# A change to a kernel

A Trainium2 kernel in raw Bass. Each change is traced through the code before it is run; then its result is given, and at the end why.

## The inputs

From the reference program:

~~~python
D_MODEL = 1024
BATCH = 1
SEQ = 1024
DEPTH = 1
CHUNK = 64
S5_WIDTH = 512
S5_GROUP = 16
S5_GROUPS = S5_WIDTH // S5_GROUP
S5_STATE = 64
CONV_WIDTH = 512
CONV_K = 3
ATTN_HEADS = 8
HEAD_DIM = 64
ATTN_WIDTH = ATTN_HEADS * HEAD_DIM
Q_BLOCK = 128
N_BRANCH = 3
MIX_WIDTH = S5_WIDTH + CONV_WIDTH + ATTN_WIDTH
D_FF = 4 * D_MODEL
IN_WIDTH = S5_WIDTH + 3 * CONV_WIDTH + 3 * ATTN_WIDTH + ATTN_HEADS + N_BRANCH * D_MODEL
EPS = 1e-6
NEG_INF = -1e30
ATTN_HEADS_PER_GROUP = 8
DILATED_GROUPS = ((128, 1), (512, 4), (2048, 16))
N_DIL = len(DILATED_GROUPS)
ATTN_WIDTH_2 = ATTN_HEADS_PER_GROUP * HEAD_DIM
ROPE_DIM = HEAD_DIM // 4
ROPE_THETA = 500000.0
BLK = 128
SGU_CHUNK = 128
SGU_GROUPS = 8
SGU_WIDTH = D_MODEL // 2
SGU_GROUP_DIM = SGU_WIDTH // SGU_GROUPS
D_FF_2 = -(-8 * D_MODEL // (3 * 256)) * 256
QKV_COLS = 3 * N_DIL * ATTN_WIDTH_2
IN_COLS = QKV_COLS + 2 * SGU_WIDTH + 2 * D_MODEL
_drawn_inputs = setup_inputs
def setup_inputs(seed=0):
    out = dict(first_inputs(seed))
    for name, value in second_inputs(seed + 1).items():
        if name != "x":
            out[name + "_2"] = value
    return out
def setup_inputs(seed=0):
    import zlib
    import numpy as np
    out = dict(_drawn_inputs(seed))
    spreads = {}
    factors = {'b_gate': 8.0,
     's5_a_re': 64.0,
     's5_a_im': 112.008,
     's5_log_dt': 111.328,
     's5_b_re': 200.0,
     's5_b_im': 200.0,
     's5_c_re': 200.0,
     's5_c_im': 200.0,
     'norm1_g_2': 8.0,
     'sgu_ln_g_2': 61.824,
     'sgu_ln_b_2': 57.939,
     'b_spatial_2': 2.683,
     'norm2_g_2': 25.042,
     'final_g_2': 23.98}
    for name, (base, spread) in spreads.items():
        noise = np.random.default_rng([zlib.crc32(name.encode()), seed]).standard_normal(out[name].shape)
        drawn = base * np.exp(spread * noise) if base else spread * noise
        out[name] = __import__('jax').numpy.asarray(drawn.astype(out[name].dtype))
    for name, factor in factors.items():
        out[name] = (out[name] * factor).astype(out[name].dtype)
    return out
~~~

## The kernel

This version passes the check below. Parts that the changes do not touch are left out, as marked.

~~~python
from contextlib import ExitStack
import concourse.bass as bass
from concourse import mybir
F32 = mybir.dt.float32
F32R = mybir.dt.float32r
I32 = mybir.dt.int32
ALU = mybir.AluOpType
ACT = mybir.ActivationFunctionType
AX = mybir.AxisListType.X
P = 128
L = 1024
D = 1024
KT = D // P
HALF = 512
EPS = 1e-6
# ... lines 16 to 19 left out
DFF = 4 * D
O_U, O_X, O_B, O_C = 0, 512, 1024, 1536
O_Q, O_K, O_V, O_F, O_G = 2048, 2560, 3072, 3584, 3592
DFF2 = 2816
NDIL = 3
O2_QKV, O2_U, O2_V, O2_GA, O2_GB = 0, 4608, 5120, 5632, 6656
SC, NC = 8, 128
GB = 8
V_NORM = 0
V_BG = 7 * KT
# ... lines 30 to 46 left out
    def __init__(self, sem):
        self.sem, self.n = sem, 0
    def take(self, n):
        base = self.n
        self.n += n
        return base
def hybrid_kernel(nc, A, out, upto=99):
    ctx = ExitStack()
    with ctx:
        def sb(name, shape, dt=F32, at=ctx):
            return at.enter_context(nc.sbuf_tensor(name, shape, dt))
        def sig(name):
            return Signal(ctx.enter_context(nc.semaphore(name)))
        ps = ctx.enter_context(nc.psum_tensor("ps", [P, 8, HALF], F32))
        scratch = {n: nc.dram_tensor(n, s, F32).ap() for n, s in (
            ("x_keep", [P, KT, L]), ("y_keep", [3, P, 4, L]), ("dil_keep", [NDIL, L, HEADS, HD + 2]))}
# ... lines 63 to 67 left out
        ones = cst[:, 4 * P:5 * P]
# ... lines 69 to 74 left out
        rstd = sb("rstd", [P, L])
        bf = sb("bf", [P, 1])
        raw = [sb(f"raw{j}", [P, UNIT]) for j in range(2)]
# ... lines 78 to 83 stand in the diff
            at = ExitStack()
            made = [sb(n, s, d, at) for n, s, d in items]
            at.close()
            return made
# ... lines 88 to 106 left out
        at_big = ExitStack()
        big = sb("big", [P, KT, L], F32, at_big)
# ... lines 109 to 117 stand in the diff
        at_big.close()
        (COSR, SINR, Q2, K2, V2, rt, rp, PB2, PT2, OS, mx2) = phase([
# ... lines 120 to 134 left out
        s_hi, s_lo, s_begun = sig("unit_hi_ready"), sig("unit_lo_ready"), sig("unit_begun")
        pe_a, pe_b = sig("pe_tile_a"), sig("pe_tile_b")
        dve_a, dve_b, act_a, act_b = sig("dve_took_a"), sig("dve_took_b"), sig("act_took_a"), sig("act_took_b")
        dv, ac, po, pe_s = sig("dve_step"), sig("act_step"), sig("pool_step"), sig("pe_step")
        d_in, d_in2 = sig("loaded"), sig("loaded_more")
        d_out, d_out_pool = sig("stored"), sig("stored_by_gpsimd")
        d_const, d_vec = sig("constants_loaded"), sig("vectors_loaded")
        def unit_no(c, i=None, per=2):
            return c, i, per
        def upto_unit(u, off):
            c, i, per = u
            return c + off if i is None else per * i + (c + off)
        def load_unit(sp, u, src, shape):
            c, i, per = u
            if c >= 2:
# ... lines 150 to 158 stand in the diff
            if c >= 2:
                act.wait_ge(s_begun.sem, upto_unit(u, 0))
            nc.scalar.activation(whi[c % 2][:, :], raw[c % 2][:, :], ACT.Copy).then_inc(s_hi.sem, 1)
        def split_lo(pool, u):
            c, i, per = u
            if c >= N_UNITS and i is None:
                return
            pool.wait_ge(s_hi.sem, upto_unit(u, 1))
            nc.gpsimd.tensor_tensor(wlo[c % 2][:, :], raw[c % 2][:, :], whi[c % 2][:, :].bitcast(F32),
                                    ALU.subtract).then_inc(s_lo.sem, 1)
# ... lines 169 to 176 left out
        def unit_view(c, ks):
            cols = 1024 if ks == 4 else UNIT
            hi_lo = [w[c % 2][:, 0:cols].rearrange("p (k n) -> p k n", k=ks) for w in (whi, wlo)]
            return lambda a, k, lo, n: hi_lo[a][:, k, lo:lo + n]
        def feature_tiles(pe, u, ks, src, bank, waits, ready):
            w = unit_view(u[0], ks)
            pe.wait_ge(s_lo.sem, upto_unit(u, 1))
            for n in range(4):
                m, half = n // 2, n % 2
                for s, v in waits(n):
# ... lines 187 to 192 stand in the diff
            def __init__(self):
# ... lines 194 to 208 stand in the diff
            return b
        class LoadX(Stage):
            def __init__(self):
                super().__init__()
                self.a, self.da = pe_a.take(16), dve_a.take(16)
                self.i = (d_in.take(64), d_in2.take(64))
            def act(self, e):
                for t in range(8):
                    if t >= 2:
                        e.wait_ge(pe_a.sem, self.a + 2 * (t - 1))
                    e.dma_start(sq[:, t % 2, :], A["x"][0, t * P:(t + 1) * P, :]).then_inc((d_in, d_in2)[t % 2].sem, 16)
# ... lines 220 to 232 left out
            def dve(self, e):
                for n in range(16):
                    t, q = n // 2, n % 2
                    e.wait_ge(pe_a.sem, self.a + n + 1)
                    nc.vector.tensor_copy(big[:, 4 * q:4 * q + 4, t * P:(t + 1) * P],
                                          ps[:, n % 4, :].rearrange("p (k t) -> p k t", k=4)).then_inc(dve_a.sem, 1)
        class Vectors(Stage):
            def __init__(self):
                super().__init__()
                self.p, self.d = pe_s.take(1), dv.take(1)
            def pe(self, e):
                self.begin(e)
                e.wait_ge(d_vec.sem, 16 * 10)
                nc.tensor.transpose(ps[:, 4, 0:V_N], ht[0:V_N, 0, 0:P], ident[0:V_N, 0:V_N]).then_inc(pe_s.sem, 1)
            def dve(self, e):
# ... lines 248 to 348 stand in the diff
                d_out.take(16)
            def act(self, e):
# ... lines 351 to 369 stand in the diff
                                                   in1=rstd[:, :], op0=ALU.mult, op1=ALU.mult).then_inc(dv.sem, 1)
                for n in range(16):
                    e.wait_ge(pe_a.sem, self.a + n + 1)
# ... lines 373 to 379 stand in the diff
                    t, q = n // 2, n % 2
                    if n >= 4:
                        e.wait_ge(dve_a.sem, self.da + n - 3)
                    for j in range(4):
                        last = nc.tensor.transpose(ps[:, n % 4, j * P:(j + 1) * P],
# ... lines 385 to 429 stand in the diff
            def __init__(self, w_in, gate_col, w_branch, bias):
                super().__init__()
                self.w_in, self.gate_col, self.wb, self.bias = w_in, gate_col, w_branch, bias
                nb = self.nb = len(w_branch)
                self.u = take_units(8 * nb)
                self.a, self.b = pe_a.take(16 * nb), pe_b.take(16 * nb)
# ... lines 436 to 443 stand in the diff
                return 8 * i + (self.d[b] + (n - 3 if b == 1 else 2 * n - 6))
            def sp(self, e):
# ... lines 446 to 450 left out
            def act(self, e):
                self.begin(e)
                for b in range(self.nb):
# ... lines 454 to 465 stand in the diff
                            nc.scalar.activation(bcur[:, :], vecs[:, bass.ds(2 * i + (self.bias + 8 * b), 2)],
                                                 ACT.Copy).then_inc(ac.sem, 1)
                        split_hi(e, unit_no(self.u + 8 * b + 1, i))
                        for n in range(4):
                            if n == 0 and self.bias is not None:
                                e.wait_ge(ac.sem, i + (self.ac + self.per * b + 5))
# ... lines 472 to 475 left out
                            else:
                                nc.scalar.activation(
                                    gate[:, n, :], ps[:, n, :], ACT.Sigmoid,
# ... lines 479 to 496 stand in the diff
                            e.wait_ge(act_a.sem, 4 * i + (self.aa + 16 * b + n + 1))
                            e.wait_ge(pe_b.sem, 4 * i + (self.b + 16 * b + n + 1))
# ... lines 499 to 501 left out
                            else:
                                nc.vector.tensor_tensor(gate[:, n, :], gate[:, n, :], ps[:, 4 + n, :],
                                                        ALU.mult).then_inc(dv.sem, 1)
# ... lines 505 to 528 stand in the diff
                return [unit_no(first + j, i, per) for j in range(self.g + 1)]
            def slots(self, e, ups, down):
# ... lines 531 to 533 left out
                with e.Fori(0, pairs) as i:
                    for c in range(2):
                        us = self.units_of(c, i)
                        ups(c + 1, i, us[:-1])
                        down(c, i, us[-1])
                for c in range(2 * pairs, n):
                    us = self.units_of(c, None)
# ... lines 541 to 546 left out
            def at(base, step, c, i):
                return base + step * c if i is None else 2 * step * i + (base + step * c)
            def sp(self, e):
                def col(c, i):
                    return 256 * c if i is None else e.snap(512 * i + 256 * c)
                def ups(c, i, us):
                    for w, u in zip(self.ups, us):
                        load_unit(e, u, w[:, bass.ds(col(c, i), 256)].rearrange("(k p) n -> p k n", p=P), (KT, 256))
# ... lines 555 to 560 stand in the diff
                    split_hi(e, (us[0][0] + 1,) + us[0][1:])
                    for n in range(4):
                        if not (i is None and c == 0):
                            e.wait_ge(dv.sem, self.at(self.d, 8, c - 1, i) + (2 * n + 1))
                        e.wait_ge(pe_a.sem, self.at(self.a, 4 * self.g, c, i) + (n + 1))
                        nc.scalar.activation(fr[:, n, :], ps[:, n, :], ACT.Relu if self.g == 1 else ACT.Silu
                                             ).then_inc(act_a.sem, 1)
                    if self.g == 2:
                        split_hi(e, (us[1][0] + 1,) + us[1][1:])
                def down(c, i, u):
# ... lines 571 to 580 stand in the diff
                        e.wait_ge(dv.sem, self.at(self.d, 8, c, i) + (2 * n + 2))
                        nc.gpsimd.tensor_tensor(f_lo[:, c % 2, n // 2, (n % 2) * HALF:(n % 2 + 1) * HALF],
                                                fv[:, n % 2, :],
                                                f_hi[:, c % 2, n // 2, (n % 2) * HALF:(n % 2 + 1) * HALF].bitcast(F32),
                                                ALU.subtract).then_inc(po.sem, 1)
                def down(c, i, u):
                    split_lo(e, (u[0] + 1,) + u[1:])
                self.slots(e, ups, down)
            def dve(self, e):
                self.begin(e)
                def ups(c, i, us):
# ... lines 592 to 604 left out
                def down(c, i, u):
                    for t in range(16):
                        m, half = t // 2, t % 2
                        e.wait_ge(pe_b.sem, self.at(self.b, 16, c, i) + (t + 1))
                        e.wait_ge(dve_b.sem, self.at(self.db, 16, c, i) + (t - 15))
                        dst = big[:, m, half * HALF:(half + 1) * HALF]
# ... lines 611 to 624 stand in the diff
                    w = unit_view(u[0], 2)
                    e.wait_ge(s_lo.sem, upto_unit(u, 1))
                    e.wait_ge(po.sem, self.at(self.o, 4, c, i) + 5)
                    for t in range(16):
                        m, half = t // 2, t % 2
                        e.wait_ge(dve_b.sem, self.at(self.db, 16, c, i) + (t - 3))
# ... lines 631 to 642 left out
            def __init__(self):
                super().__init__()
                self.u = take_units(2)
                self.a, self.aa = pe_a.take(16), act_a.take(16)
                self.out = d_out.take(64)
# ... lines 648 to 722 left out
                    e.dma_start(scratch["y_keep"][0, :, f, :], YA[:, :]).then_inc(d_out.sem, 16)
# ... lines 724 to 966 left out
            def __init__(self):
                super().__init__()
                self.u = take_units(6)
                self.a, self.aa = pe_a.take(24), act_a.take(8)
                self.d = dv.take(1 + 2 * 14)
                self.out = d_out.take(16)
# ... lines 973 to 989 left out
                e.dma_start(scratch["y_keep"][1], cacc[:, :, :]).then_inc(d_out.sem, 16)
            def pool(self, e):
                for k in range(6):
                    split_lo(e, unit_no(self.u + k + 1))
# ... lines 994 to 1019 left out
            def pe(self, e):
                self.begin(e)
                for j in range(2):
                    feature_tiles(e, unit_no(self.u + 3 * j), KT, H, 0,
                                  lambda n: [(dv, self.d + 1 + 14 * (j - 1) + 7 * (n // 2 + 1))] if j else [], pe_a)
                    feature_tiles(e, unit_no(self.u + 3 * j + 1), KT, H, 4, lambda n: [], pe_a)
                    feature_tiles(e, unit_no(self.u + 3 * j + 2), KT, H, 0,
                                  lambda n: [(act_a, self.aa + 4 * j + n + 1)], pe_a)
        class Decay(Stage):
            def __init__(self):
                super().__init__()
                self.u = take_units(1)
                self.a, self.d, self.c = pe_a.take(2), dv.take(6), ac.take(3)
# ... lines 1033 to 1044 left out
            def pool(self, e):
                split_lo(e, unit_no(self.u + 1))
# ... lines 1047 to 1063 left out
            def pe(self, e):
                self.begin(e)
                u = unit_no(self.u)
                w = unit_view(u[0], KT)
                e.wait_ge(s_lo.sem, upto_unit(u, 1))
                for half in range(2):
                    mm3(ps[:, half, :], lambda a, k: w(a, k, 0, P),
                        lambda b, k: H[b][:, k, half * HALF:(half + 1) * HALF], KT, half == 0).then_inc(pe_a.sem, 1)
# ... lines 1072 to 1102 left out
                    e.dma_start(scratch["y_keep"][2], Yc[:, :, :]).then_inc(d_out.sem, 16)
            def pool(self, e):
                for k in range(3):
                    split_lo(e, unit_no(self.u + k + 1))
# ... lines 1107 to 1203 left out
        class Rope(Stage):
            def __init__(self):
                super().__init__()
                self.i, self.d, self.c = d_in.take(16), dv.take(10), ac.take(3)
# ... lines 1208 to 1215 left out
            def dve(self, e):
# ... lines 1217 to 1231 left out
                step(nc.vector.tensor_scalar(ang, ang, 3.1415925, -3.1415925, ALU.min, ALU.max))
                e.wait_ge(ac.sem, self.c + 2)
# ... lines 1234 to 1241 stand in the diff
                self.a, self.da = pe_a.take(16 + 8), dve_a.take(16 + 8)
                self.b, self.db = pe_b.take(8), dve_b.take(8)
                self.p, self.d, self.c = pe_s.take(8), dv.take(32 + 8), ac.take(8)
                d_out_pool.take(16 * 8)
            def sp(self, e):
                for k in range(3):
# ... lines 1248 to 1259 stand in the diff
                        last = nc.scalar.activation(
                            PB2[:, b % 2, h, lo:256],
# ... lines 1262 to 1264 left out
            def pool(self, e):
# ... lines 1266 to 1268 left out
                for b in range(8):
                    e.wait_ge(dv.sem, self.d + 32 + b + 1)
# ... lines 1271 to 1277 stand in the diff
                        j, half = n // 2, n % 2
# ... lines 1279 to 1311 left out
                for b in range(8):
# ... lines 1313 to 1324 left out
                    e.wait_ge(pe_s.sem, self.p + b + 1)
# ... lines 1326 to 1333 stand in the diff
                w = unit_view(u[0], KT)
                e.wait_ge(s_lo.sem, upto_unit(u, 1))
# ... lines 1336 to 1382 left out
            def __init__(self):
                super().__init__()
                self.i = (d_in.take(64), d_in2.take(64))
                self.d, self.c = dv.take(8 * 16), ac.take(8)
                self.a, self.da = pe_a.take(8), dve_a.take(8)
                d_out.take(16)
# ... lines 1389 to 1398 left out
                e.dma_start(scratch["y_keep"][0], Yd[:, :, :]).then_inc(d_out.sem, 16)
# ... lines 1400 to 1483 left out
                e.dma_start(scratch["y_keep"][1], gu[:, :, :]).then_inc(d_out.sem, 16)
            def pool(self, e):
                for k in range(4):
                    split_lo(e, unit_no(self.u + k + 1))
# ... lines 1488 to 1547 left out
        w_branch = A["w_branch"][0]
        stages = []
        def add(stage, stores=True):
            if isinstance(stage, S5):
                stage.close()
# ... lines 1553 to 1558 stand in the diff
        add(Norm(V_NORM))
        add(S5())
        add(Conv())
# ... lines 1562 to 1587 stand in the diff
        def _(sp):
            sp.dma_start(cst[:, :], A["constants"]).then_inc(d_const.sem, 16)
            for n, name in enumerate(("g_pre_mix", "g_post_mix", "g_pre_mlp", "g_post_mlp", "norm1_g_2", "norm2_g_2",
                                      "final_g_2")):
                v = A[name].rearrange("(k p) -> k p", p=P) if len(A[name].shape) == 1 else A[name][0].rearrange("(k p) -> k p", p=P)
                sp.dma_start(ht[8 * n:8 * n + 8, 0, 0:P], v).then_inc(d_vec.sem, 16)
# ... lines 1594 to 1655 left out
~~~

## The check

Each version is built for the chip and then run in the instruction-level simulator with its race detector on. The run must end, and the outputs must be finite and agree with the reference within bounds. A version can fail by a data race, a semaphore race, a deadlock, NaN or inf, wrong values, a read of memory that it has not written, or a refusal by the build. The simulator fills memory that was never written with NaN and refuses most reads of bytes that still belong to an earlier tile. The race detector takes semaphore waits and drains, with what follows from them, as order. Queue order serves between TensorE's matmuls and transposes, except in the row-tile case below; on another engine it does not order a compute instruction's write after an earlier compute instruction's read, whatever the distance. It also counts as data races, when nothing orders them, two engines on one PSUM bank and 32-partition quadrant, reads included; two matmuls from different row tiles of one tiling mode into one bank and quadrant; and two Pool instructions in which different Q7 cores both read or both write the same 16 partitions, the cores being counted from each operand's start partition. A wait on an engine's compute instruction covers its earlier compute instructions. Most reads of SBUF or PSUM bytes last written under another tensor's name are refused, padding included.

## Change 1, to the kernel above

~~~diff
--- before.py
+++ after.py
@@ -78,6 +78,8 @@
         whi = [sb(f"whi{j}", [P, UNIT], F32R) for j in range(2)]
         wlo = [sb(f"wlo{j}", [P, UNIT], F32R) for j in range(2)]
         h_hi = sb("h_hi", [P, KT, L], F32R)
+        with ExitStack() as at_low:
+            xh = sb("xh", [P, KT, L], F32, at_low)
         h_lo = sb("h_lo", [P, KT, L], F32R)
         H = (h_hi, h_lo)
         def phase(items):
@@ -109,9 +111,8 @@
         (y_hi, y_lo, yt, gate, bcur) = phase([
             ("y_hi", [P, 4, L], F32R), ("y_lo", [P, 4, L], F32R),
             ("yt", [P, 2, L], F32), ("gate", [P, 4, HALF], F32), ("bcur", [P, 2], F32)])
-        (xr, sq, ssp, ht) = phase([
-            ("xr", [P, KT, L], F32), ("sq", [P, 2, L], F32),
-            ("ssp", [P, L], F32), ("ht", [P, 2, L], F32)])
+        (xr, sq, ht) = phase([
+            ("xr", [P, KT, L], F32), ("sq", [P, 3, L], F32), ("ht", [P, 2, L], F32)])
         (f_hi, f_lo, fr, fv) = phase([
             ("f_hi", [P, 2, 2, L], F32R), ("f_lo", [P, 2, 2, L], F32R),
             ("fr", [P, 4, HALF], F32), ("fv", [P, 2, HALF], F32)])
@@ -150,9 +151,9 @@
                 sp.wait_ge(s_lo.sem, upto_unit(u, -1))
             k, n = shape
             sp.dma_start(raw[c % 2][:, 0:k * n].rearrange("p (k n) -> p k n", k=k), src).then_inc(ld[c % 2].sem, 16)
-        def split_hi(act, u):
+        def split_hi(act, u, early=False):
             c, i, per = u
-            if c >= N_UNITS and i is None:
+            if i is None and (c >= N_UNITS or (c in early_units and not early)):
                 return
             half = 16 * (c // 2 + 1)
             act.wait_ge(ld[c % 2].sem, half if i is None else 8 * per * i + half)
@@ -187,6 +188,24 @@
                     pe.wait_ge(s.sem, v)
                 mm3(ps[:, bank + n, :], lambda a, k: w(a, k, m * P, P),
                     lambda b, k: src[b][:, k, half * HALF:(half + 1) * HALF], ks, n == 0).then_inc(ready.sem, 1)
+        def first_tiles(pe, u, src, waits, ready, kwait):
+            w = unit_view(u[0], KT)
+            pe.wait_ge(s_lo.sem, upto_unit(u, 1))
+            for n in range(4):
+                for s, v in waits(n):
+                    pe.wait_ge(s.sem, v)
+            for k in range(KT):
+                kwait(k)
+                for n in range(4):
+                    m, half = n // 2, n % 2
+                    for q, (a, b) in enumerate(((0, 0), (0, 1), (1, 0))):
+                        last = nc.tensor.matmul(ps[:, n, :], w(a, k, m * P, P),
+                                                src[b][:, k, half * HALF:(half + 1) * HALF],
+                                                start=(k == 0 and q == 0), stop=(k == KT - 1 and q == 2))
+                        if k == 0 and n == 0 and q == 0:
+                            last.then_inc(s_begun.sem, 1)
+                    if k == KT - 1:
+                        last.then_inc(ready.sem, 1)
         compute_signals = [pe_a, pe_b, dve_a, dve_b, act_a, act_b, dv, ac, po, pe_s, d_in, d_in2]
         marks = [{}, {}]
         class Stage:
@@ -194,15 +213,16 @@
                 self.after = [(x, n) for x, n in marks[-1].items() if n and marks[-2].get(x, 0) != n]
             def close(self, stores=True):
                 marks.append({x: x.n for x in compute_signals + ([d_out, d_out_pool] if stores else [])})
-            def begin(self, e):
+            def begin(self, e, stores=True):
                 for x, n in self.after:
-                    e.wait_ge(x.sem, n)
+                    if stores or x not in (d_out, d_out_pool):
+                        e.wait_ge(x.sem, n)
             def sp(self, e): pass
             def act(self, e): pass
             def pool(self, e): pass
             def dve(self, e): pass
             def pe(self, e): pass
-        units = [0]
+        units, early_units = [0], []
         def take_units(n):
             b = units[0]
             units[0] += n
@@ -248,101 +268,104 @@
                 e.wait_ge(pe_s.sem, self.p + 1)
                 nc.vector.tensor_copy(vecs[:, :], ps[:, 4, 0:V_N]).then_inc(dv.sem, 1)
         class Rstd:
-            def __init__(self):
-                self.a, self.d, self.p = ac.take(9), dv.take(10), pe_s.take(1)
-            def act(self, e):
+            def __init__(self, bank):
+                self.bank = bank
+                self.a, self.d, self.p = ac.take(9), dv.take(2), pe_s.take(8)
+            def act(self, e, final):
                 for k in range(KT):
-                    if k >= 2:
-                        e.wait_ge(dv.sem, self.d + k - 1)
-                    nc.scalar.activation(sq[:, k % 2, :], big[:, k, :], ACT.Square).then_inc(ac.sem, 1)
-                e.wait_ge(dv.sem, self.d + 9)
+                    for x, n in final(k):
+                        e.wait_ge(x.sem, n)
+                    if k >= 3:
+                        e.wait_ge(pe_s.sem, self.p + k - 2)
+                    nc.scalar.activation(sq[:, k % 3, :], big[:, k, :], ACT.Square).then_inc(ac.sem, 1)
+                e.wait_ge(dv.sem, self.d + 1)
                 nc.scalar.activation(rstd[:, :], rstd[:, :], ACT.Sqrt).then_inc(ac.sem, 1)
             def dve(self, e):
+                e.wait_ge(pe_s.sem, self.p + 8)
+                nc.vector.tensor_scalar(rstd[:, :], ps[:, self.bank:self.bank + 2, :].rearrange("p a n -> p (a n)"),
+                                        1.0 / D, EPS, ALU.mult, ALU.add).then_inc(dv.sem, 1)
+                e.wait_ge(ac.sem, self.a + 9)
+                nc.vector.reciprocal(rstd[:, :], rstd[:, :]).then_inc(dv.sem, 1)
+                e.wait_ge(dv.sem, self.d + 2)
+            def pe(self, e):
                 for k in range(KT):
                     e.wait_ge(ac.sem, self.a + k + 1)
-                    if k == 0:
-                        nc.vector.tensor_copy(ssp[:, :], sq[:, 0, :]).then_inc(dv.sem, 1)
-                    else:
-                        e.wait_ge(dv.sem, self.d + k)
-                        nc.vector.tensor_tensor(ssp[:, :], ssp[:, :], sq[:, k % 2, :], ALU.add).then_inc(dv.sem, 1)
-                e.wait_ge(pe_s.sem, self.p + 1)
-                nc.vector.tensor_scalar(rstd[:, :], ps[:, 4:6, :].rearrange("p a n -> p (a n)"), 1.0 / D, EPS,
-                                        ALU.mult, ALU.add).then_inc(dv.sem, 1)
-                e.wait_ge(ac.sem, self.a + 9)
-                nc.vector.reciprocal(rstd[:, :], rstd[:, :]).then_inc(dv.sem, 1)
-                e.wait_ge(dv.sem, self.d + 10)
-            def pe(self, e):
-                e.wait_ge(dv.sem, self.d + 8)
-                for half in range(2):
-                    last = nc.tensor.matmul(ps[:, 4 + half, :], ones, ssp[:, half * HALF:(half + 1) * HALF],
-                                            start=True, stop=True)
-                last.then_inc(pe_s.sem, 1)
+                    for half in range(2):
+                        last = nc.tensor.matmul(ps[:, self.bank + half, :], ones,
+                                                sq[:, k % 3, half * HALF:(half + 1) * HALF],
+                                                start=k == 0, stop=k == KT - 1)
+                    last.then_inc(pe_s.sem, 1)
         def vec(row, k):
             return vecs[:, row + k:row + k + 1]
+        def after_a(k):
+            return max(2 * k, 1)
+        def after_b(k):
+            return min(2 * k + 3, 2 * KT)
+        def in_pairs(a, b):
+            for k in range(KT):
+                a(k)
+                if k:
+                    b(k - 1)
+            b(KT - 1)
         class Norm(Stage):
-            def __init__(self, row):
+            def __init__(self, row, post=None, x=None, x_in=None, final=None, bank=4, keep=False):
                 super().__init__()
-                self.row, self.r = row, Rstd()
-                self.a, self.d, self.o = ac.take(8), dv.take(8), po.take(8)
+                self.row, self.post, self.x, self.x_in, self.final, self.keep = row, post, x, x_in, final, keep
+                if post is not None:
+                    self.r0, self.d0 = Rstd(bank), dv.take(16)
+                self.r = Rstd(4)
+                self.a, self.d = ac.take(8), dv.take(16)
+                early_units.append(units[0] + 1)
+                self.next_unit = units[0]
+                if keep:
+                    d_out.take(16)
+            def ready(self, k):
+                return [(dv, self.d + after_b(k))]
             def act(self, e):
-                self.begin(e)
-                self.r.act(e)
+                if self.final is None:
+                    self.begin(e)
+                final = self.final or (lambda k: [])
+                if self.post is not None:
+                    self.r0.act(e, final)
+                    final = lambda k: [(dv, self.d0 + after_b(k))]
+                self.r.act(e, final)
+                if self.keep:
+                    e.dma_start(scratch["x_keep"], big[:, :, :]).then_inc(d_out.sem, 16)
                 for k in range(KT):
-                    e.wait_ge(dv.sem, self.d + k + 1)
+                    e.wait_ge(dv.sem, self.d + after_a(k))
                     nc.scalar.activation(h_hi[:, k, :], ht[:, k % 2, :], ACT.Copy).then_inc(ac.sem, 1)
+                    if k == 4:
+                        split_hi(e, unit_no(self.next_unit + 1), early=True)
             def dve(self, e):
-                self.begin(e)
+                if self.final is None:
+                    self.begin(e)
+                if self.post is not None:
+                    self.r0.dve(e)
+                    e.wait_ge(d_in.sem, self.x_in + 16)
+                    def scale(k):
+                        nc.vector.scalar_tensor_tensor(out=big[:, k, :], in0=big[:, k, :], scalar=vec(self.post, k),
+                                                       in1=rstd[:, :], op0=ALU.mult, op1=ALU.mult).then_inc(dv.sem, 1)
+                    def add_x(k):
+                        e.wait_ge(dv.sem, self.d0 + after_a(k))
+                        nc.vector.tensor_tensor(big[:, k, :], big[:, k, :], self.x[:, k, :], ALU.add).then_inc(dv.sem, 1)
+                    in_pairs(scale, add_x)
                 self.r.dve(e)
-                for k in range(KT):
+                def normed(k):
                     if k >= 2:
-                        e.wait_ge(po.sem, self.o + k - 1)
+                        e.wait_ge(dv.sem, self.d + after_b(k - 2))
                     nc.vector.scalar_tensor_tensor(out=ht[:, k % 2, :], in0=big[:, k, :], scalar=vec(self.row, k),
                                                    in1=rstd[:, :], op0=ALU.mult, op1=ALU.mult).then_inc(dv.sem, 1)
-            def pool(self, e):
-                self.begin(e)
-                for k in range(KT):
+                def low(k):
                     e.wait_ge(ac.sem, self.a + k + 1)
-                    nc.gpsimd.tensor_tensor(h_lo[:, k, :], ht[:, k % 2, :], h_hi[:, k, :].bitcast(F32),
-                                            ALU.subtract).then_inc(po.sem, 1)
+                    nc.vector.tensor_tensor(h_lo[:, k, :], ht[:, k % 2, :], h_hi[:, k, :].bitcast(F32),
+                                            ALU.subtract).then_inc(dv.sem, 1)
+                in_pairs(normed, low)
             def pe(self, e):
-                self.begin(e)
+                if self.final is None:
+                    self.begin(e)
+                if self.post is not None:
+                    self.r0.pe(e)
                 self.r.pe(e)
-        class Residual(Stage):
-            def __init__(self, row, keep=True):
-                super().__init__()
-                self.row, self.keep = row, keep
-                self.r = Rstd() if row is not None else None
-                self.d = dv.take(8 + (8 if self.r else 0))
-                self.i = d_in.take(16)
-                if keep:
-                    d_out.take(16)
-            def act(self, e):
-                self.begin(e)
-                e.dma_start(xr[:, :, :], scratch["x_keep"]).then_inc(d_in.sem, 16)
-                if self.r:
-                    self.r.act(e)
-                if self.keep:
-                    e.wait_ge(dv.sem, self.d + (16 if self.r else 8))
-                    e.wait_ge(d_in.sem, self.i + 16)
-                    e.dma_start(scratch["x_keep"], big[:, :, :]).then_inc(d_out.sem, 16)
-            def dve(self, e):
-                self.begin(e)
-                n = 0
-                if self.r:
-                    self.r.dve(e)
-                    for k in range(KT):
-                        nc.vector.scalar_tensor_tensor(out=big[:, k, :], in0=big[:, k, :], scalar=vec(self.row, k),
-                                                       in1=rstd[:, :], op0=ALU.mult, op1=ALU.mult).then_inc(dv.sem, 1)
-                    n = KT
-                e.wait_ge(d_in.sem, self.i + 16)
-                for k in range(KT):
-                    if n:
-                        e.wait_ge(dv.sem, self.d + k + 1)
-                    nc.vector.tensor_tensor(big[:, k, :], big[:, k, :], xr[:, k, :], ALU.add).then_inc(dv.sem, 1)
-            def pe(self, e):
-                self.begin(e)
-                if self.r:
-                    self.r.pe(e)
         class Store0(Stage):
             def __init__(self):
                 super().__init__()
@@ -351,19 +374,17 @@
                 self.begin(e)
                 e.dma_start(scratch["x_keep"], big[:, :, :]).then_inc(d_out.sem, 16)
         class Final(Stage):
-            def __init__(self):
+            def __init__(self, final):
                 super().__init__()
-                self.r = Rstd()
+                self.final, self.r = final, Rstd(0)
                 self.d, self.a, self.da = dv.take(8), pe_a.take(16), dve_a.take(16)
                 d_out.take(16 * 8)
             def act(self, e):
-                self.begin(e)
-                self.r.act(e)
+                self.r.act(e, self.final)
                 for t in range(8):
                     e.wait_ge(dve_a.sem, self.da + 2 * t + 2)
                     e.dma_start(out[0, t * P:(t + 1) * P, :], xr[:, t, :]).then_inc(d_out.sem, 16)
             def dve(self, e):
-                self.begin(e)
                 self.r.dve(e)
                 for k in range(KT):
                     nc.vector.scalar_tensor_tensor(out=big[:, k, :], in0=big[:, k, :], scalar=vec(V_NORM + 6 * KT, k),
@@ -373,7 +394,6 @@
                     nc.vector.tensor_copy(xr[:, n // 2, (n % 2) * HALF:(n % 2 + 1) * HALF],
                                           ps[:, n % 4, :]).then_inc(dve_a.sem, 1)
             def pe(self, e):
-                self.begin(e)
                 self.r.pe(e)
                 e.wait_ge(dv.sem, self.d + 8)
                 for n in range(16):
@@ -385,45 +405,53 @@
                                                    big[:, 4 * q + j, t * P:(t + 1) * P], ident)
                     last.then_inc(pe_a.sem, 1)
         class Out(Stage):
-            def __init__(self, w):
+            def __init__(self, w, merge, add_x):
                 super().__init__()
-                self.w = w
+                self.w, self.merge, self.add_x = w, merge, add_x
                 self.u, self.a, self.da = take_units(4), pe_a.take(16), dve_a.take(16)
-                self.ac, self.o = ac.take(8), po.take(8)
+                self.ac, self.d, self.x_in = ac.take(8), dv.take(8), d_in.take(16)
+            def final(self, k):
+                return [(dve_a, self.da + 2 * k + 2)]
             def sp(self, e):
                 for j in range(4):
                     load_unit(e, unit_no(self.u + j), w_cols(self.w, 0, 256 * j, KT, 256), (KT, 256))
             def act(self, e):
-                self.begin(e)
+                e.wait_ge(pe_a.sem, self.a)
                 for k in range(KT):
+                    e.wait_ge(dv.sem, self.merge.final(k))
                     nc.scalar.activation(h_hi[:, k, :], big[:, k, :], ACT.Copy).then_inc(ac.sem, 1)
+                e.wait_ge(pe_b.sem, self.merge.b + 16 * self.merge.nb)
+                e.dma_start(xr[:, :, :], scratch["x_keep"]).then_inc(d_in.sem, 16)
                 with e.Fori(0, 2) as i:
                     for j in range(2):
                         split_hi(e, unit_no(self.u + 1 + j, i))
             def pool(self, e):
-                self.begin(e)
-                for k in range(KT):
-                    e.wait_ge(ac.sem, self.ac + k + 1)
-                    nc.gpsimd.tensor_tensor(h_lo[:, k, :], big[:, k, :], h_hi[:, k, :].bitcast(F32),
-                                            ALU.subtract).then_inc(po.sem, 1)
                 with e.Fori(0, 2) as i:
                     for j in range(2):
                         split_lo(e, unit_no(self.u + 1 + j, i))
             def dve(self, e):
-                self.begin(e)
+                for k in range(KT):
+                    e.wait_ge(ac.sem, self.ac + k + 1)
+                    nc.vector.tensor_tensor(h_lo[:, k, :], big[:, k, :], h_hi[:, k, :].bitcast(F32),
+                                            ALU.subtract).then_inc(dv.sem, 1)
+                e.wait_ge(dv.sem, self.d + 8)
+                if self.add_x:
+                    e.wait_ge(d_in.sem, self.x_in + 16)
                 with e.Fori(0, 2) as i:
                     for n in range(8):
                         e.wait_ge(pe_a.sem, 8 * i + (self.a + n + 1))
-                        k = n // 2
-                        nc.vector.tensor_copy(big[:, bass.ds(4 * i + k, 1), (n % 2) * HALF:(n % 2 + 1) * HALF],
-                                              ps[:, n % 4, :].unsqueeze(1)).then_inc(dve_a.sem, 1)
+                        at = (slice(None), bass.ds(4 * i + n // 2, 1), slice((n % 2) * HALF, (n % 2 + 1) * HALF))
+                        if self.add_x:
+                            nc.vector.tensor_tensor(big[at], ps[:, n % 4, :].unsqueeze(1), xr[at], ALU.add
+                                                    ).then_inc(dve_a.sem, 1)
+                        else:
+                            nc.vector.tensor_copy(big[at], ps[:, n % 4, :].unsqueeze(1)).then_inc(dve_a.sem, 1)
             def pe(self, e):
-                self.begin(e)
-                e.wait_ge(po.sem, self.o + 8)
-                with e.Fori(0, 2) as i:
-                    for j in range(2):
-                        feature_tiles(e, unit_no(self.u + j, i), KT, H, 0,
-                                      lambda n: [(dve_a, 8 * i + (self.da + 4 * j + n - 3))], pe_a)
+                first_tiles(e, unit_no(self.u), H, lambda n: [], pe_a,
+                            lambda k: e.wait_ge(dv.sem, self.d + k + 1))
+                for j in range(1, 4):
+                    feature_tiles(e, unit_no(self.u + j), KT, H, 0,
+                                  lambda n: [(dve_a, self.da + 4 * j + n - 3)], pe_a)
         def w_cols(w, row0, col0, ks, n):
             return w[row0:row0 + ks * P, col0:col0 + n].rearrange("(k p) n -> p k n", p=P)
         class Merge(Stage):
@@ -436,8 +464,10 @@
                 self.aa = act_a.take(16 * nb)
                 self.d = [dv.take(16 if b == 0 else 32) for b in range(nb)]
                 self.per = 4 if bias is None else 8
-                self.ac, self.o = ac.take(self.per * nb), po.take(4 * nb)
+                self.ac, self.lo = ac.take(self.per * nb), dve_a.take(4 * nb)
                 self.i = (d_in.take(32 * nb), d_in2.take(32 * nb))
+            def final(self, k):
+                return self.d[-1] + 4 * (k + 1)
             def taken(self, b, i, n):
                 if b == 0:
                     return 4 * i + (self.d[0] + n - 3)
@@ -454,12 +484,15 @@
                     for k in range(4):
                         n = 4 * b + k
                         if n >= 2:
-                            e.wait_ge(po.sem, self.o + n - 1)
-                        if n >= 4 and k == 0:
+                            e.wait_ge(dve_a.sem, self.lo + n - 1)
+                        e.dma_start(yt[:, k % 2, :], scratch["y_keep"][b, :, k, :]).then_inc((d_in, d_in2)[k % 2].sem, 16)
+                        if k == 0:
+                            continue
+                        if k == 1 and b:
                             e.wait_ge(pe_b.sem, self.b + 16 * b)
-                        e.dma_start(yt[:, k % 2, :], scratch["y_keep"][b, :, k, :]).then_inc((d_in, d_in2)[k % 2].sem, 16)
-                        e.wait_ge((d_in, d_in2)[k % 2].sem, self.i[k % 2] + 16 * (n // 2 + 1))
-                        nc.scalar.activation(y_hi[:, k, :], yt[:, k % 2, :], ACT.Copy).then_inc(ac.sem, 1)
+                        for kk in (0, 1) if k == 1 else (k,):
+                            e.wait_ge((d_in, d_in2)[kk % 2].sem, self.i[kk % 2] + 16 * ((4 * b + kk) // 2 + 1))
+                            nc.scalar.activation(y_hi[:, kk, :], yt[:, kk % 2, :], ACT.Copy).then_inc(ac.sem, 1)
                     with e.Fori(0, 4) as i:
                         if self.bias is not None:
                             e.wait_ge(act_a.sem, 4 * i + (self.aa + 16 * b))
@@ -479,18 +512,17 @@
                                     bias=bcur[:, n // 2:n // 2 + 1]).then_inc(act_a.sem, 1)
                         split_hi(e, unit_no(self.u + 8 * b + 2, i))
             def pool(self, e):
-                self.begin(e)
                 for b in range(self.nb):
-                    for k in range(4):
-                        e.wait_ge(ac.sem, self.ac + self.per * b + k + 1)
-                        nc.gpsimd.tensor_tensor(y_lo[:, k, :], yt[:, k % 2, :], y_hi[:, k, :].bitcast(F32),
-                                                ALU.subtract).then_inc(po.sem, 1)
                     with e.Fori(0, 4) as i:
                         split_lo(e, unit_no(self.u + 8 * b + 1, i))
                         split_lo(e, unit_no(self.u + 8 * b + 2, i))
             def dve(self, e):
                 self.begin(e)
                 for b in range(self.nb):
+                    for k in range(4):
+                        e.wait_ge(ac.sem, self.ac + self.per * b + k + 1)
+                        nc.vector.tensor_tensor(y_lo[:, k, :], yt[:, k % 2, :], y_hi[:, k, :].bitcast(F32),
+                                                ALU.subtract).then_inc(dve_a.sem, 1)
                     with e.Fori(0, 4) as i:
                         for n in range(4):
                             dst = big[:, bass.ds(2 * i + n // 2, 1), (n % 2) * HALF:(n % 2 + 1) * HALF]
@@ -505,24 +537,28 @@
                                 e.wait_ge(dv.sem, 8 * i + (self.d[b] + 2 * n + 1))
                                 nc.vector.tensor_tensor(dst, dst, gate[:, n, :].unsqueeze(1), ALU.add).then_inc(dv.sem, 1)
             def pe(self, e):
-                self.begin(e)
+                self.begin(e, stores=False)
                 for b in range(self.nb):
-                    e.wait_ge(po.sem, self.o + 4 * b + 4)
                     with e.Fori(0, 4) as i:
                         feature_tiles(e, unit_no(self.u + 8 * b, i), KT, H, 0,
                                       lambda n: [(act_a, 4 * i + (self.aa + 16 * b + n - 3))], pe_a)
+                        e.wait_ge(dve_a.sem, self.lo + 4 * b + 4)
                         feature_tiles(e, unit_no(self.u + 8 * b + 1, i), 4, (y_hi, y_lo), 4,
                                       lambda n: [(dv, self.taken(b, i, n))], pe_b)
         class FeedForward(Stage):
-            def __init__(self, ups, down, width):
+            def __init__(self, ups, down, width, norm, onto_x, load_x=False):
                 super().__init__()
+                self.norm, self.onto_x, self.stored = norm, onto_x, d_out.n
+                self.x_in = d_in.take(16) if load_x else None
                 self.ups, self.down, self.n = ups, down, width // 256
                 self.g = len(ups)
                 n = self.n
                 self.u = take_units(n * (self.g + 1))
                 self.a, self.b = pe_a.take(4 * self.g * n), pe_b.take(16 * n)
                 self.aa, self.db, self.d = act_a.take(4 * n), dve_b.take(16 * n), dv.take(8 * n)
-                self.o = po.take(4 * n + 1)
+                self.o = po.take(4 * n) - 1 if onto_x else po.take(4 * n + 1)
+            def final(self, k):
+                return [(po, self.o + 4 * self.n + 1), (dve_b, self.db + 16 * (self.n - 1) + 2 * k + 2)]
             def units_of(self, c, i):
                 per = 2 * (self.g + 1)
                 first = self.u + self.g + (self.g + 1) * c
@@ -555,6 +591,10 @@
                 def down(c, i, u):
                     load_unit(e, u, self.down[bass.ds(col(c, i), 256), :].rearrange("(k p) n -> p k n", p=P), (2, D))
                 self.slots(e, ups, down)
+                if self.x_in is not None:
+                    e.wait_ge(d_out.sem, self.stored)
+                    e.wait_ge(pe_a.sem, self.a + 4 * self.g * self.n)
+                    e.dma_start(xh[:, :, :], scratch["x_keep"]).then_inc(d_in.sem, 16)
             def act(self, e):
                 self.begin(e)
                 def ups(c, i, us):
@@ -571,10 +611,14 @@
                     split_hi(e, (u[0] + 1,) + u[1:])
                 self.slots(e, ups, down)
             def pool(self, e):
-                self.begin(e)
-                nc.gpsimd.memset(big[:, :, :], 0.0).then_inc(po.sem, 1)
+                split_lo(e, unit_no(self.u + 1))
+                self.begin(e)
+                if not self.onto_x:
+                    e.wait_ge(d_out.sem, self.stored)
+                    nc.gpsimd.memset(big[:, :, :], 0.0).then_inc(po.sem, 1)
                 def ups(c, i, us):
-                    split_lo(e, (us[0][0] + 1,) + us[0][1:])
+                    if not (c == 0 and i is None):
+                        split_lo(e, (us[0][0] + 1,) + us[0][1:])
                     if self.g == 2:
                         split_lo(e, (us[1][0] + 1,) + us[1][1:])
                     for n in range(4):
@@ -611,14 +655,17 @@
                         nc.vector.tensor_tensor(dst, dst, ps[:, 4 + t % 4, :], ALU.add).then_inc(dve_b.sem, 1)
                 self.slots(e, ups, down)
             def pe(self, e):
-                self.begin(e)
                 def ups(c, i, us):
                     first = i is None and c == 0
-                    if self.g == 1:
+                    if first:
+                        first_tiles(e, us[0], H, lambda n: [], pe_a,
+                                    lambda k: [e.wait_ge(x.sem, n) for x, n in self.norm.ready(k)])
+                    elif self.g == 1:
                         feature_tiles(e, us[0], KT, H, 0, lambda n: [(act_a, self.at(self.aa, 4, c, i) + (n - 3))], pe_a)
                     else:
                         feature_tiles(e, us[0], KT, H, 0,
-                                      lambda n: [] if first else [(dv, self.at(self.d, 8, c, i) + (2 * n - 7))], pe_a)
+                                      lambda n: [(dv, self.at(self.d, 8, c, i) + (2 * n - 7))], pe_a)
+                    if self.g == 2:
                         feature_tiles(e, us[1], KT, H, 0,
                                       lambda n: [(act_a, self.at(self.aa, 4, c, i) + (n + 1))], pe_a)
                 def down(c, i, u):
@@ -1234,8 +1281,9 @@
                 step(nc.vector.tensor_scalar(ang2, ang2, -1.0, 1.5707963267948966, ALU.mult, ALU.add))
                 step(nc.vector.tensor_scalar(SINR[:, :], SINR[:, :], c_rsgn, None, ALU.mult))
         class Dilated(Stage):
-            def __init__(self, g, hg):
+            def __init__(self, g, hg, norm=None):
                 super().__init__()
+                self.norm, self.stored = norm, d_out_pool.n
                 self.g, self.hg, self.dil = g, hg, (1, 4, 8)[g]
                 self.prev = [(b > 0, b % 2 == 1, False)[g] for b in range(8)]
                 self.u = take_units(3)
@@ -1248,12 +1296,14 @@
                     c = O2_QKV + 1536 * k + 512 * self.g + 256 * self.hg
                     load_unit(e, unit_no(self.u + k), w_cols(A["w_in_2"][0], 0, c, KT, 256), (KT, 256))
             def act(self, e):
-                self.begin(e)
+                self.begin(e, stores=False)
                 for k in range(3):
                     split_hi(e, unit_no(self.u + k + 1))
                 for b in range(8):
                     lo = 0 if self.prev[b] else P
                     e.wait_ge(dve_a.sem, self.da + 16 + b + 1)
+                    if b == 0 and self.stored:
+                        e.wait_ge(d_out_pool.sem, self.stored)
                     if b >= 2:
                         e.wait_ge(pe_b.sem, self.b + b - 1)
                     for h in range(4):
@@ -1271,7 +1321,7 @@
                     s, st = ((b * P, 1), (b // 2 + 4 * P * (b % 2), 4), (b, 8))[self.g]
                     e.dma_start(dst[s:s + st * (P - 1) + 1:st], OS[:, b, :, :]).then_inc(d_out_pool.sem, 16)
             def dve(self, e):
-                self.begin(e)
+                self.begin(e, stores=False)
                 dil = self.dil
                 for k, X in enumerate((Q2, K2)):
                     for n in range(4):
@@ -1326,8 +1376,12 @@
                     nc.vector.tensor_copy(OS[:, b, :, 0:HD], ps[:, 6 + b % 2, 0:256].rearrange("p (h n) -> p h n", h=4)
                                           ).then_inc(dv.sem, 1)
             def pe(self, e):
-                self.begin(e)
-                for k in range(2):
+                if self.norm is None:
+                    self.begin(e, stores=False)
+                else:
+                    first_tiles(e, unit_no(self.u), H, lambda n: [], pe_a,
+                                lambda k: [e.wait_ge(x.sem, n) for x, n in self.norm.ready(k)])
+                for k in range(0 if self.norm is None else 1, 2):
                     feature_tiles(e, unit_no(self.u + k), KT, H, 0,
                                   lambda n: [(dve_a, self.da + 4 * (k - 1) + n + 1)] if k else [], pe_a)
                 u = unit_no(self.u + 2)
@@ -1553,6 +1607,7 @@
             else:
                 stage.close(stores)
             stages.append(stage)
+            return stage
         add(LoadX())
         add(Vectors())
         add(Store0(), False)
@@ -1562,26 +1617,23 @@
         add(Decay())
         for hg in range(2):
             add(Attention(hg))
-        add(Merge(A["w_in"][0], [O_G + D * b for b in range(3)], [w_branch[512 * b:512 * b + 512] for b in range(3)], V_BG))
-        add(Out(A["w_out"][0]))
-        add(Residual(V_NORM + KT), False)
-        add(Norm(V_NORM + 2 * KT))
-        add(FeedForward([A["w_ff1"][0]], A["w_ff2"][0], DFF))
-        add(Residual(V_NORM + 3 * KT), False)
-        add(Norm(V_NORM + 4 * KT))
+        merge = add(Merge(A["w_in"][0], [O_G + D * b for b in range(3)],
+                          [w_branch[512 * b:512 * b + 512] for b in range(3)], V_BG))
+        mixed = add(Out(A["w_out"][0], merge, add_x=False))
+        norm = add(Norm(V_NORM + 2 * KT, post=V_NORM + KT, x=xr, x_in=mixed.x_in, final=mixed.final, keep=True), False)
+        ff = add(FeedForward([A["w_ff1"][0]], A["w_ff2"][0], DFF, norm, onto_x=False, load_x=True))
+        norm = add(Norm(V_NORM + 4 * KT, post=V_NORM + 3 * KT, x=xh, x_in=ff.x_in, final=ff.final, bank=0, keep=True))
         add(Rope())
         for g in range(NDIL):
             for hg in range(2):
-                add(Dilated(g, hg))
+                add(Dilated(g, hg, norm if g + hg == 0 else None))
         add(Combine())
         add(Spatial())
-        add(Merge(A["w_in_2"][0], [O2_GA, O2_GB], [A["w_proj_attn_2"][0], A["w_proj_sgu_2"][0]], None))
-        add(Out(A["w_out_2"][0]))
-        add(Residual(None), False)
-        add(Norm(V_NORM + 5 * KT))
-        add(FeedForward([A["w_ffn_gate_2"][0], A["w_ffn_up_2"][0]], A["w_ffn_down_2"][0], DFF2))
-        add(Residual(None, keep=False))
-        add(Final())
+        merge = add(Merge(A["w_in_2"][0], [O2_GA, O2_GB], [A["w_proj_attn_2"][0], A["w_proj_sgu_2"][0]], None))
+        mixed = add(Out(A["w_out_2"][0], merge, add_x=True))
+        norm = add(Norm(V_NORM + 5 * KT, final=mixed.final))
+        ff = add(FeedForward([A["w_ffn_gate_2"][0], A["w_ffn_up_2"][0]], A["w_ffn_down_2"][0], DFF2, norm, onto_x=True))
+        add(Final(ff.final))
         N_UNITS = units[0]
         block = ctx.enter_context(nc.Block())
         @block.sync
~~~

### Trace

1. The diff, hunk by hunk.
- `xh` [P, KT, L] is allocated under `at_low`, released, and then `h_lo` of equal size is allocated.
- The phase becomes xr 32 KiB, `sq` three slots (12 KiB) and `ht` 8 KiB; `ssp` goes.
- `split_hi` skips `early_units`; `first_tiles` is new (banks 0-3, k outermost); `begin` gains `stores`.
- `Rstd(bank)` sums squares on TensorE, with pe_s 8 and dv 2.
- `Norm` absorbs `Residual`, and the low part moves to VectorE.
- `Final` and `Out` lose `begin`. `Merge` moves y_lo to VectorE on dve_a.
- `FeedForward` gets `stored`, `x_in`, `onto_x` and `final`. `Dilated` gets `norm` and weaker begins. The stage list changes.

2. Space. The old phase was 32+8+4+8 = 52 KiB; the new one is 32+12+8 = 52 KiB. If release returns the space, `xh` and `h_lo` share their bytes and the total does not grow.
Offsets: xr 0-32 lies over y_hi/y_lo and f_hi/f_lo. sq 32-44 lies over yt, the front of gate, fr and fv. ht 44-52 lies over the end of gate and bcur.

3. `in_pairs` issues a0, a1, b0, a2, b1, ..., a7, b6, b7. Positions: a0=1, a1=2, a2=4, a7=14; b0=3, b1=5, b6=15, b7=16. `after_a` gives 1, 2, 4, 14; `after_b` gives 3, 5, 15 and min(17,16)=16. Both match. `normed(2)` waits on position 3, `low(0)`, which itself waited on the ScalarE copy, so both readers of ht slot 0 are finished.

4. Rstd. Does `sq[:, k % 3, :]` overwrite a slot in use? k=3 waits pe_s p+1, k=7 waits p+5; each is the reader of that slot. A second Rstd in one Norm starts slots 0-2 without a pe_s wait. Its `final` waits dv d0+3, and VectorE reached that only after `e.wait_ge(pe_s.sem, self.p + 8)` of r0. dv order on VectorE is 2, 16, 2, 16, as the constructor takes them; ac is 9, 9, 8. PSUM: `start=k == 0` clears each bank once, and the halves use separate banks.

5. Rstd banks. Norm after Out uses 4-5; their last readers are Merge's VectorE reads, before Out's VectorE work. Norm after the first FeedForward uses 0-1 for r0: the Relu reads of 0-3 precede the Square whose ac count TensorE awaits. Its second Rstd uses 4-5, and the dve_b reads of 4-7 precede the dv values awaited. Final uses 0-1, then `wait_ge(dv.sem, self.d + 8)` precedes the transposes into 0-3.

6. Merge. For b=0: k=0 issues its DMA and continues; k=1 issues its DMA, then waits and copies both; k=2 waits dve_a lo+1, the y_lo of slot 0, which followed the ScalarE read. For b=1, k=0 has n=4 and waits lo+3; k=1 waits pe_b 16 before y_hi changes. VectorE's y_lo waits ac, hence also that pe_b. TensorE waits lo+4b+4 before branch tiles. Could ScalarE waiting at pe_b stop the gate tiles? Those of branch b-1 have already had their sigmoids issued, so nothing circular arises.

7. Out. `self.merge.final(k)` is d[-1]+4(k+1). Each i yields 8 increments for two chunks, so chunk 0 ends at 4 and chunk 7 at 32. `e.wait_ge(pe_a.sem, self.a)` protects h_hi from the gate tiles, and h_lo through ac. xr overlays y_hi/y_lo, and its load waits for all of pe_b. TensorE has no begin: `kwait(0)` needs dv d+1, behind ac, behind every sigmoid read of banks 0-3. VectorE waits d+8 before overwriting big, and each ac count before it covers ScalarE's reads. TensorE unit 1 waits dve_a da+1..da+4, unit 3 da+9..da+12: right for four banks. `final(k)` = da+2k+2 is both halves of chunk k.

8. Early split. Unit u (next) is split by Out's last trip, 1+1+2 = u_out+4. Norm at k=4 splits u+1, waiting for s_begun u+1, that is, unit u begun. Is that circular? Unit u begins in `first_tiles` after `norm.ready(0)` = dv d+3, which needs only ac a+1; ScalarE has issued five copies. TensorE has finished `r.pe`. It closes. For the first Norm, c=1 skips the begun wait. Unit 0's split stands in lines left out. Pool's `split_lo(e, unit_no(self.u + 1))` comes before begin and needs only s_hi; the later call is skipped, so s_lo keeps its count.

9. `first_tiles` interleaves four groups, each in its own bank, with start only at k=0, q=0. s_begun rises once and ready four times at k=7. h_hi is covered by low's ac wait. The Trainium skill's PSUM page says a `first_mm` clears its own bank, so the groups do not disturb each other.

10. xh. SP waits `d_out >= stored` (Norm's x_keep store included) and pe_a a+4gn, all readers of h_lo through the up projections. Down tiles read f_hi/f_lo. The next Norm waits d_in before `add_x` reads xh. Later `low(0)` overwrites those bytes, behind dv d0+16, Square, TensorE and the second Rstd. Every h_lo chunk is rewritten under its own name before TensorE reads it. SP's wait does not starve TensorE, whose up and down units were loaded before it.

11. x_keep and big. The store follows Squares gated by all 16 adds. Pool's memset waits `self.stored`; Rope's default begin includes d_out after the second store. `onto_x` sets o = base-1, so o+5 = base+4 and final's o+4n+1 = base+4n; both are right. In final, db+16(n-1)+2k+2 is chunk k's last addition. Sq over fr/fv also needs pool finished, hence the po wait.

12. Skipped begins and marks. FeedForward after Norm sees changed dv, ac and pe_s; dve_a and d_in of Out lie behind those. Rope omits d_in, but Norm's VectorE waited for it before its dv increments.

13. Dilated. TensorE writes PSUM only and may pass stores. ScalarE waits d_out_pool at b=0. The printed OS copy on VectorE sits behind pe_s, which should follow ScalarE's PB2. Does VectorE write the other OS columns before dve_a da+17? Those lines are left out. First Dilated's `first_tiles` runs beside Rope; it uses banks 0-3, and Rope's printed lines touch no PSUM.

14. Forecast: no printed line yields a fault. The riskiest new access is the xh DMA over h_lo, closed by `e.wait_ge(pe_a.sem, self.a + 4 * self.g * self.n)`. The remaining doubt is the unseen OS columns in Dilated, which would be a data race. A pass is expected.

Verdict before the run: it passes the check (chance of passing: 75 in 100).

### Result

The version passed the check.

## Why change 1 passed

A near version failed with a data race:

~~~text
RaceCondition: Single-core race (core 0)
WRITE(fv) without proper synchronization with prior op WRITE(fv) which is Pool instruction #271, but this WRITE is only synchronized with Pool instructions through #270.
Prior Instruction I-2774 :  PL Memset wait:S[pe_step]>=161 out=[dt.float32@fv_set:[[1024, 128], [1, 1]]] mode=Const constant=0  update:S[pool_step]++1
Current Instruction I-7501 : DVE TensorTensor wait:S[pe_tile_a]>=529 out=[dt.float32@fv_set:[[1024, 128], [1, 512]]] in=[dt.float32@fr_set:[[2048, 128], [1, 512]], dt.float32@ps_set:[[4096, 128], [1, 512]]] op=AluOpType.mult  update:S[dve_step]++1
~~~

From that version to this one:

~~~diff
--- before.py
+++ after.py
@@ -557,5 +557,5 @@
                 self.a, self.b = pe_a.take(4 * self.g * n), pe_b.take(16 * n)
                 self.aa, self.db, self.d = act_a.take(4 * n), dve_b.take(16 * n), dv.take(8 * n)
-                self.o = po.take(4 * n + 1)
+                self.o = po.take(4 * n) - 1 if onto_x else po.take(4 * n + 1)
             def final(self, k):
                 return [(po, self.o + 4 * self.n + 1), (dve_b, self.db + 16 * (self.n - 1) + 2 * k + 2)]
@@ -614,7 +614,5 @@
                 split_lo(e, unit_no(self.u + 1))
                 self.begin(e)
-                if self.onto_x:
-                    nc.gpsimd.memset(fv[:, 0, 0:1], 0.0).then_inc(po.sem, 1)
-                else:
+                if not self.onto_x:
                     e.wait_ge(d_out.sem, self.stored)
                     nc.gpsimd.memset(big[:, :, :], 0.0).then_inc(po.sem, 1)
~~~

The easiest place to break is the second FeedForward's first use of `fv`. TensorE has no begin there, and Pool's `split_lo(e, unit_no(self.u + 1))` stands before Pool's begin. The first product in `fv` therefore waits for up-projection tiles, whose weights need that early split and nothing later from Pool.

The near version put `nc.gpsimd.memset(fv[:, 0, 0:1], 0.0)` after the split and begin. The message shows it as Pool #271, while VectorE's `mult` into `fv` is synchronized only through #270, likely the early split. Two writes to `fv` were thus unordered. The rule, from the check and the message, is that a wait on an engine's compute instruction covers it and its earlier compute instructions, not a later one.

The passing code has no `fv` write on Pool: `if not self.onto_x:` guards the only memset in FeedForward's `pool`, the one on `big`. That removes one po increment, and `po.take(4 * n) - 1` repays it: `o+5` is base+4, the fourth low-part subtraction, and final's `o+4n+1` is base+4n. In the first FeedForward the memset of `big` keeps its own increment, and TensorE's `+ 5` wait for the down tiles covers it before the additions into `big`.

On a chip. No chip run of this version is shown, and a pass in the simulator leaves that open.

The trace in hindsight. Step 11 decided it for the counts: it recounted `self.o` with no memset and found both waits exact. It did not ask whether VectorE's first `fv` write could pass a Pool instruction; no Pool write of `fv` is printed.

Step 11 is false in "gated by all 16 adds": the 16 VectorE instructions are eight scalings and eight additions. The conclusion about the store stands.

Step 13 rested on left-out lines, the other OS columns and Rope's missing part. The run settles that doubt for this checker: no race was reported. Step 8 left the split of unit 0 to unseen lines.

To carry over. When an engine's weight split is moved ahead of its begin, check that each later instruction of that engine which writes a shared buffer is itself covered by a wait of the next writer; when such an instruction is dropped, recount every wait on its semaphore.
